# A change to a kernel

A Trainium2 kernel in Tile for eight cores. Each change is traced through the code before it is run; then its result is given, and at the end why.

## The reference

~~~python
import jax, jax.numpy as jnp
from jax import lax
import numpy as np
D_MODEL = 2048
BATCH = 1
SEQ = 512
DEPTH = 1
D_RWKV = D_MODEL // 2
D_POOL = D_MODEL - D_RWKV
HEAD_SIZE = 64
N_HEADS = D_RWKV // HEAD_SIZE
DECAY_LORA = 64
ICLR_LORA = 64
VRES_LORA = 32
POOL_WINDOWS = (2, 4, 8, 16)
N_POOL_GROUPS = len(POOL_WINDOWS)
POOL_GROUP_DIM = D_POOL // N_POOL_GROUPS
D_PLE = 256
N_SHIFT = 3 * D_RWKV + DECAY_LORA + ICLR_LORA
N_IN = N_SHIFT + D_RWKV + 2 * D_POOL
RMS_EPS = 1e-6
GN_EPS = 64e-5
KK_EPS = 1e-12
kernel_name = "hybrid_rwkv7_multiscale_pool_trunk"
def rms_norm(x, g):
    xf = x.astype(jnp.float32)
    y = xf * lax.rsqrt(jnp.mean(xf * xf, axis=-1, keepdims=True) + RMS_EPS)
    return (y * g.astype(jnp.float32)).astype(x.dtype)
def token_shift(s):
    return jnp.pad(s, ((0, 0), (1, 0), (0, 0)))[:, :-1]
def wkv7_scan(r, w, k, v, kk, a):
    B, T, H, N = r.shape
    def step(S, inp):
        r_t, w_t, k_t, v_t, kk_t, a_t = inp
        sa = jnp.einsum('bhvk,bhk->bhv', S, -kk_t)
        S = (S * w_t[:, :, None, :]
             + sa[..., None] * (kk_t * a_t)[:, :, None, :]
             + v_t[..., None] * k_t[:, :, None, :])
        y_t = jnp.einsum('bhvk,bhk->bhv', S, r_t)
        return S, y_t
    xs = tuple(jnp.moveaxis(t, 1, 0) for t in (r, w, k, v, kk, a))
    S0 = jnp.zeros((B, H, N, N), jnp.float32)
    _, ys = lax.scan(step, S0, xs)
    return jnp.moveaxis(ys, 0, 1)
def head_group_norm(y, w, b):
    B, T, H, N = y.shape
    mean = jnp.mean(y, axis=-1, keepdims=True)
    var = jnp.mean(jnp.square(y - mean), axis=-1, keepdims=True)
    yn = (y - mean) * lax.rsqrt(var + GN_EPS)
    return yn.reshape(B, T, H * N) * w.astype(jnp.float32) + b.astype(jnp.float32)
def causal_multiscale_pool(u):
    B, T, _ = u.shape
    ug = u.astype(jnp.float32).reshape(B, T, N_POOL_GROUPS, POOL_GROUP_DIM)
    c = jnp.cumsum(ug, axis=1)
    pos = jnp.arange(1, T + 1, dtype=jnp.float32)
    means = []
    for g, win in enumerate(POOL_WINDOWS):
        cg = c[:, :, g]
        prev = jnp.pad(cg, ((0, 0), (win, 0), (0, 0)))[:, :T]
        cnt = jnp.minimum(pos, jnp.float32(win))
        means.append((cg - prev) / cnt[None, :, None])
    mean = jnp.stack(means, axis=2)
    return mean - ug
def setup_float32(seed: int = 0) -> dict:
    key = jax.random.key(0)
    ks = jax.random.split(key, 24)
    f32 = jnp.float32
    nrm = lambda k, s, sc: jax.random.normal(k, s, f32) * sc
    L = DEPTH
    return {
        "x": nrm(ks[0], (BATCH, SEQ, D_MODEL), 1.0),
        "p": nrm(ks[1], (DEPTH, BATCH, SEQ, D_PLE), 1.0),
        "norm_g": 1.0 + nrm(ks[2], (L, D_MODEL), 0.02),
        "w_in": nrm(ks[3], (L, D_MODEL, N_IN), D_MODEL ** -0.5),
        "mu": jax.random.uniform(ks[4], (L, N_SHIFT), f32),
        "w0": jax.random.uniform(ks[5], (L, D_RWKV), f32, minval=-6.0, maxval=1.0),
        "w_up": nrm(ks[6], (L, DECAY_LORA, D_RWKV), 0.1 * DECAY_LORA ** -0.5),
        "a0": nrm(ks[7], (L, D_RWKV), 0.1),
        "a_up": nrm(ks[8], (L, ICLR_LORA, D_RWKV), 0.1 * ICLR_LORA ** -0.5),
        "v0": nrm(ks[9], (L - 1, D_RWKV), 0.1),
        "v_down": nrm(ks[10], (L - 1, D_RWKV, VRES_LORA), D_RWKV ** -0.5),
        "v_up": nrm(ks[11], (L - 1, VRES_LORA, D_RWKV), 0.5 * VRES_LORA ** -0.5),
        "k_k": 0.85 + nrm(ks[12], (L, D_RWKV), 0.02),
        "k_a": 1.0 + nrm(ks[13], (L, D_RWKV), 0.02),
        "r_k": nrm(ks[14], (L, N_HEADS, HEAD_SIZE), 0.1),
        "ln_w": 1.0 + nrm(ks[15], (L, D_RWKV), 0.02),
        "ln_b": nrm(ks[16], (L, D_RWKV), 0.01),
        "w_pool": nrm(ks[17], (L, N_POOL_GROUPS, POOL_GROUP_DIM, POOL_GROUP_DIM), POOL_GROUP_DIM ** -0.5),
        "pool_scale": 0.5 + nrm(ks[18], (L, D_POOL), 0.05),
        "w_out": nrm(ks[19], (L, D_MODEL, D_MODEL), D_MODEL ** -0.5),
        "w_ple": nrm(ks[20], (L, D_PLE, D_MODEL), D_PLE ** -0.5),
        "w_pg": nrm(ks[21], (L, D_MODEL, D_MODEL), D_MODEL ** -0.5),
        "b_pg": nrm(ks[22], (L, D_MODEL), 0.01),
        "final_g": 1.0 + nrm(ks[23], (D_MODEL,), 0.02),
    }
def reference_float32(x, p, norm_g, w_in, mu, w0, w_up, a0, a_up, v0, v_down, v_up, k_k, k_a, r_k,
              ln_w, ln_b, w_pool, pool_scale, w_out, w_ple, w_pg, b_pg, final_g):
    B, T, _ = x.shape
    dt = x.dtype
    f32 = jnp.float32
    v_first = None
    o1 = D_RWKV
    o2 = 2 * D_RWKV
    o3 = 3 * D_RWKV
    o4 = o3 + DECAY_LORA
    for i in range(DEPTH):
        h = rms_norm(x, norm_g[i])
        z = jnp.einsum('btd,dn->btn', h, w_in[i])
        zs = z[..., :N_SHIFT]
        g_rwkv = z[..., N_SHIFT:N_SHIFT + D_RWKV]
        u = z[..., N_SHIFT + D_RWKV:N_SHIFT + D_RWKV + D_POOL]
        g_pool = z[..., N_SHIFT + D_RWKV + D_POOL:]
        zs = zs + (token_shift(zs) - zs) * mu[i]
        r = zs[..., :o1]
        k = zs[..., o1:o2]
        v = zs[..., o2:o3]
        wd = zs[..., o3:o4]
        ad = zs[..., o4:]
        w_loglog = -jax.nn.softplus(-(w0[i] + jnp.tanh(wd) @ w_up[i])) - 0.5
        decay = jnp.exp(-jnp.exp(w_loglog.astype(f32)))
        a = jax.nn.sigmoid(a0[i] + ad @ a_up[i])
        if i == 0:
            v_first = v
        else:
            nu = jax.nn.sigmoid(v0[i - 1] + (v @ v_down[i - 1]) @ v_up[i - 1])
            v = v + (v_first - v) * nu
        kk = (k * k_k[i]).astype(f32).reshape(B, T, N_HEADS, HEAD_SIZE)
        kk = kk / jnp.maximum(jnp.linalg.norm(kk, axis=-1, keepdims=True), KK_EPS)
        k = k * (1.0 + (a - 1.0) * k_a[i])
        rh = r.astype(f32).reshape(B, T, N_HEADS, HEAD_SIZE)
        kh = k.astype(f32).reshape(B, T, N_HEADS, HEAD_SIZE)
        vh = v.astype(f32).reshape(B, T, N_HEADS, HEAD_SIZE)
        ah = a.astype(f32).reshape(B, T, N_HEADS, HEAD_SIZE)
        wh = decay.reshape(B, T, N_HEADS, HEAD_SIZE)
        y = wkv7_scan(rh, wh, kh, vh, kk, ah)
        y = head_group_norm(y, ln_w[i], ln_b[i])
        bonus = jnp.sum(rh * kh * r_k[i].astype(f32), axis=-1, keepdims=True) * vh
        y_rwkv = (y + bonus.reshape(B, T, D_RWKV)).astype(dt) * jax.nn.silu(g_rwkv)
        d = causal_multiscale_pool(u).astype(dt)
        y_pool = jnp.einsum('btgc,gcd->btgd', d, w_pool[i]).reshape(B, T, D_POOL)
        y_pool = y_pool * pool_scale[i] * jax.nn.silu(g_pool)
        y_mix = jnp.concatenate([y_rwkv, y_pool], axis=-1)
        x = x + jnp.einsum('btc,cd->btd', y_mix, w_out[i])
        gate = jax.nn.sigmoid(jnp.einsum('btd,de->bte', x, w_pg[i]) + b_pg[i])
        x = x + gate * jnp.einsum('btq,qd->btd', p[i], w_ple[i])
    return rms_norm(x, final_g)
_drawn_inputs = setup_float32
def setup_float32(seed=0):
    import zlib
    import numpy as np
    out = dict(_drawn_inputs(seed))
    spreads = {}
    factors = {'norm_g': 3.573,
     'w_up': 52.104,
     'a0': 3.607,
     'a_up': 3.809,
     'k_k': 200.0,
     'k_a': 7.509,
     'ln_w': 64.0,
     'ln_b': 200.0,
     'pool_scale': 21.985,
     'b_pg': 200.0,
     'final_g': 23.773,
     'p': 8.0,
     'w_ple': 8.0,
     'w_pg': 8.0}
    for name, (base, spread) in spreads.items():
        noise = np.random.default_rng([zlib.crc32(name.encode()), seed]).standard_normal(out[name].shape)
        drawn = base * np.exp(spread * noise) if base else spread * noise
        out[name] = __import__('jax').numpy.asarray(drawn.astype(out[name].dtype))
    for name, factor in factors.items():
        out[name] = (out[name] * factor).astype(out[name].dtype)
    return out
def setup_inputs():
    return {k: jnp.asarray(v).astype(jnp.bfloat16) for k, v in setup_float32(0).items()}
def reference(**inputs):
    out = reference_float32(**{k: v.astype(jnp.float32) for k, v in inputs.items()})
    return jax.tree.map(lambda v: v.astype(jnp.bfloat16), out)
~~~

## The kernel

This version passes the check below. Parts that the changes do not touch are left out, as marked.

~~~python
import math
import ml_dtypes
import numpy as np
import concourse.bass as bass
from concourse import mybir
BF = mybir.dt.bfloat16
F32 = mybir.dt.float32
ACT = mybir.ActivationFunctionType
ALU = mybir.AluOpType
C8 = ("core_a", "core_b", "hbm")
SYNC = mybir.DependencyInfo(mybir.DependencyClass.Sync, mybir.DependencyReason.DATA)
def input_shard_spec():
# ... lines 13 to 32 left out
LEVELS = (2, 4, 8, 16, 32)
def _consts():
    i = np.arange(128)
    row, col = i[:, None], i[None, :]
# ... lines 37 to 67 left out
def kernel(tc, ins, outs):
    nc = tc.nc
    V, S, G, P, Y = nc.vector, nc.scalar, nc.gpsimd, nc.tensor, nc.sync
    off, cst_np = _consts()
    ncst = cst_np.shape[1]
    cst_d = nc.inline_tensor(cst_np)
    band_d = nc.inline_tensor(_bands())
    out = outs[0]
    w_in = ins["w_in"][0].rearrange("(a p) n -> p a n", p=128)
# ... lines 77 to 79 left out
    ) as ps:
        def T(shape, dt, name):
            return sb.tile(shape, dt, name=name)
        def zt(name):
            return ps.tile([128, 512], F32, name=name, tag="z", bufs=2)
        def at(name):
            return ps.tile([128, 512], F32, name=name, tag="a", bufs=3)
        def trt(name):
# ... lines 88 to 105 stand in the diff
                sem = next(sem_iter)
# ... lines 107 to 136 stand in the diff
            pi = {n: i for i, n in enumerate(names)}
            for i, base in enumerate((0, 1024, 2048)):
                Y.dma_start(out=prow[i : i + 1, :], in_=ins["mu"][0:1, bass.ds(pid * 128 + base, 128)])
            G.dma_start(out=prow[3:4, :], in_=ins["mu"][0:1, 3072:3200])
# ... lines 141 to 146 stand in the diff
            G.memset(aup[0:64, :], 0.0)
            G.dma_start(out=wup[0:64, :], in_=ins["w_up"][0])
            G.dma_start(out=aup[64:128, :], in_=ins["a_up"][0])
# ... lines 150 to 228 stand in the diff
            V.tensor_copy(out=pc[:, 0:12], in_=pp[:, 0:12])
            def col(n):
                return pc[:, pi[n] : pi[n] + 1]
            pd = T([128, 16], F32, "pd")
            V.tensor_scalar(out=pd[:, 0:4], in0=pc[:, 0:4], scalar1=-1.0, scalar2=1.0, op0=ALU.mult, op1=ALU.add)
            V.tensor_scalar(out=pd[:, 4:6], in0=pc[:, 4:6], scalar1=0.5, scalar2=None, op0=ALU.mult)
            V.tensor_scalar(out=pd[:, 6:7], in0=col("k_a"), scalar1=0.5, scalar2=None, op0=ALU.mult)
# ... lines 236 to 247 left out
            S.copy(out=pT[:].rearrange("p a t -> p (a t)"), in_=ptp[:, 0:128])
            def zmm(acc, w, low=False):
                for kk in range(16):
                    if low and kk:
                        for k0 in range(kk - 1, kk + kk // 15):
                            P.matmul(
                                acc[:, 0:1], lhsT=w[:, KT[k0], :], rhs=hlg[:, 0, k0 : k0 + 1], start=False, stop=False
# ... lines 255 to 279 stand in the diff
            S.activation(out=rn[:], in_=rn[:], func=ACT.Ln, scale=65536.0)
            S.activation(out=rn[:], in_=rn[:], func=ACT.Exp, scale=-0.5, bias=lnb[:])
            kkn = T([128, 512], BF, "kkn")
            V.scalar_tensor_tensor(out=kkn[:], in0=k_s[:], scalar=col("k_k"), in1=rn[:], op0=ALU.mult, op1=ALU.mult)
            lz = at("lz")
            for kk in range(16):
                if kk == 15:
                    for k0 in range(16):
# ... lines 288 to 294 stand in the diff
            lzf = lzg[:].rearrange("p r t -> p (r t)")
            lt1 = wk.tile([128, 512], F32, name="lt1", tag="t1")
            V.tensor_scalar(out=lt1[:], in0=lzf, scalar1=pd[:, 3:4], scalar2=None, op0=ALU.mult)
            V.scalar_tensor_tensor(
                out=lt1[:, 1:512], in0=lzf[:, 0:511], scalar=pc[:, 3:4], in1=lt1[:, 1:512], op0=ALU.mult, op1=ALU.add
# ... lines 300 to 313 left out
            f0 = T([128, 1], F32, "f0")
            S.activation(out=f0[:], in_=pa0[:, 0:1], func=ACT.Tanh, scale=0.5, bias=pd[:, 5:6])
            V.tensor_scalar(out=f0[:], in0=f0[:], scalar1=pd[:, 6:7], scalar2=pd[:, 7:8], op0=ALU.mult, op1=ALU.add)
            V.tensor_scalar(out=f0[:], in0=f0[:], scalar1=k0f[:], scalar2=None, op0=ALU.mult)
            th = wk.tile([128, 512], F32, name="th", tag="th")
            S.activation(out=th[:], in_=pw[:], func=ACT.Tanh, scale=0.5, bias=pd[:, 4:5])
            V.tensor_scalar(out=th[:], in0=th[:], scalar1=1.0, scalar2=None, op0=ALU.add)
# ... lines 321 to 327 stand in the diff
            )
            eP = T([128, 8, 65], F32, "eP")
            G.memset(eP[:, :, 0:1], 1.0)
            sc3 = sc[:].rearrange("p (c t) -> p c t", c=8)
            S.activation(out=eP[:, :, 1:65], in_=sc3, func=ACT.Exp, scale=-CS)
            eN = T([128, 512], F32, "eN")
            S.activation(out=eN[:], in_=sc[:], func=ACT.Exp, scale=CS)
# ... lines 335 to 349 left out
            V.tensor_tensor(
                out=al[:], in0=kkn[:].rearrange("p (c t) -> p c t", c=8), in1=eP[:, :, 0:64], op=ALU.mult
# ... lines 352 to 365 stand in the diff
            )
            ar = T([128, 4, 2, 2, 128], BF, "ar")
            G.memset(ar[:], 0.0)
            for h in range(2):
                hs = slice(h * 64, h * 64 + 64)
                V.tensor_copy(out=ar[hs, :, h, 0, :], in_=al[hs].rearrange("p (w c) t -> p w (c t)", w=4))
                V.tensor_copy(out=ar[hs, :, h, 1, :], in_=rt[hs].rearrange("p (w c) t -> p w (c t)", w=4))
            rkm = T([128, 512], BF, "rkm")
# ... lines 374 to 380 stand in the diff
            V.tensor_tensor(out=bv[:], in0=bon[:], in1=v_s[:], op=ALU.mult)
            V.tensor_scalar(out=bv[:], in0=bv[:], scalar1=col("ln_b"), scalar2=None, op0=ALU.add)
            b_tc = T([128, 4, 2, 128], BF, "b_tc")
            k_tc = T([128, 4, 2, 128], BF, "k_tc")
            G.memset(b_tc[:], 0.0)
            G.memset(k_tc[:], 0.0)
# ... lines 387 to 392 left out
            for src, dst in ((bt, b_tc), (kt_, k_tc)):
# ... lines 394 to 396 left out
                for c in range(2):
                    cs = slice(c * 64, c * 64 + 64)
# ... lines 399 to 416 left out
            def mask(n):
                return C(n).unsqueeze(1).broadcast_to([128, 4, 128])
            R1 = T([128, 2, 4, 128], BF, "R1")
            Z = T([128, 2, 4, 128], BF, "Z")
            X = T([128, 2, 4, 128], BF, "X")
            H = T([128, 2, 4, 128], BF, "H")
# ... lines 423 to 429 stand in the diff
                    m2 = lambda n: C(n).unsqueeze(1).broadcast_to([128, 2, 128])
                    gb_ = at("gb_")
# ... lines 432 to 439 left out
                    gk_ = at("gk_")
# ... lines 441 to 445 left out
                    g4 = gk_[:].rearrange("p (h a t) -> p h a t", h=2, a=2)
# ... lines 447 to 453 stand in the diff
                xt_ = trt("xt_")
                for b in range(4):
                    P.transpose(xt_[:, b * 128 : (b + 1) * 128], Z[:, hf, b], C("ident"))
                S.copy(out=X[:, hf], in_=blocks(xt_[:, 0:512]))
                av = at("av")
                for b in range(4):
                    w, h = 2 * hf + b // 2, b % 2
                    P.matmul(
                        av[:, b * 64 : (b + 1) * 64], lhsT=ak[:, hf, b], rhs=vt[:, w, h], start=True, stop=True
                    )
                S.copy(
# ... lines 465 to 472 stand in the diff
                    V.tensor_tensor(out=H[:, hf], in0=blocks(lx[:]), in1=mask("h%d" % s), op=ALU.mult)
                    zn = at("zn")
                    for b in range(4):
                        P.matmul(zn[:, b * 128 : (b + 1) * 128], lhsT=H[:, hf, b], rhs=Z[:, hf, b], start=True, stop=True)
                    if s != LEVELS[-1]:
                        xn = at("xn")
                        for b in range(4):
                            P.matmul(
                                xn[:, b * 128 : (b + 1) * 128], lhsT=Z[:, hf, b], rhs=H[:, hf, b], start=True, stop=True
                            )
                        S.copy(out=X[:, hf], in_=blocks(xn[:]))
                    V.tensor_copy(out=Z[:, hf], in_=blocks(zn[:]))
            Qp = T([128, 4, 3, 64], BF, "Qp")
# ... lines 486 to 492 stand in the diff
                    P.matmul(
                        wu[:, b * 128 : (b + 1) * 128], lhsT=Z[:, hf, b],
# ... lines 495 to 497 left out
                S.mul(out=wz[:, 2 * hf : 2 * hf + 2, 0::3, :], in_=w5[:, :, :, 0, :], mul=-1.0)
                S.mul(out=wp[:, 2 * hf : 2 * hf + 2], in_=w5[:, :, :, 0, :], mul=-1.0)
# ... lines 500 to 514 left out
                mp = at("mp")
                for b in range(4):
                    w, c = 2 * hf + b // 2, b % 2
                    P.matmul(mp[:, b * 128 : (b + 1) * 128], lhsT=C("ident"), rhs=C("ident"), start=True, stop=False)
                    P.matmul(
                        mp[:, b * 128 : (b + 1) * 128], lhsT=wp[:, w].rearrange("p h f -> p (h f)"), rhs=b_tc[:, w, c],
# ... lines 521 to 575 stand in the diff
                    P.matmul(cp[:], lhsT=k_tc[:, w, ci], rhs=vt[:, w].rearrange("p h f -> p (h f)"), start=False, stop=(c == 0))
                    if c:
                        P.matmul(cp[:], lhsT=Mt[:, c], rhs=ST[:, c], start=False, stop=True)
                    V.scalar_tensor_tensor(
                        out=ST[:, c + 1], in0=cp[:], scalar=eP[:, c, 64:65], in1=C("ones"), op0=ALU.mult, op1=ALU.mult
# ... lines 581 to 586 left out
                for h in range(2):
                    o_ = yps[:, h * 64 : h * 64 + 64]
# ... lines 589 to 594 left out
                ws = slice(w * 128, (w + 1) * 128)
# ... lines 596 to 609 left out
                ytp = trt("ytp")
                P.transpose(ytp[:, 0:128], yn[:], C("ident"))
                rg = wk.tile([128, 128], F32, name="rg", tag="rg")
                V.scalar_tensor_tensor(
                    out=rg[:], in0=ytp[:, 0:128], scalar=col("ln_w"), in1=bv[:, ws], op0=ALU.mult, op1=ALU.add
                )
# ... lines 616 to 663 stand in the diff
                    out=gt[:], in0=gt[:], scalar=1.0, in1=ple[:, w, :], op0=ALU.add, op1=ALU.mult
# ... lines 665 to 679 stand in the diff
~~~

## The check

Each version is built for the chip and then run in the instruction-level simulator with its race detector on. The run must end, and the outputs must be finite and agree with the reference within bounds. A version can fail by a data race, a semaphore race, a deadlock, NaN or inf, wrong values, a read of memory that it has not written, or a refusal by the build. The simulator fills memory that was never written with NaN and refuses most reads of bytes that still belong to an earlier tile. Tile gives a tile its slot at its first write; tiles of one tag take their slots in the order in which the code first writes them, while other ready work may be reordered; a deadlock over slots is found when the kernel is built. The race detector takes semaphore waits and drains, with what follows from them, as order. Queue order serves between TensorE's matmuls and transposes, except in the row-tile case below; on another engine it does not order a compute instruction's write after an earlier compute instruction's read, whatever the distance. It also counts as data races, when nothing orders them, two engines on one PSUM bank and 32-partition quadrant, reads included; two matmuls from different row tiles of one tiling mode into one bank and quadrant; and two Pool instructions in which different Q7 cores both read or both write the same 16 partitions, the cores being counted from each operand's start partition. A wait on an engine's compute instruction covers its earlier compute instructions. Most reads of SBUF or PSUM bytes last written under another tensor's name are refused, padding included.

## Change 1, to the kernel above

~~~diff
--- before.py
+++ after.py
@@ -88,18 +88,20 @@
             return ps.tile([128, 1024], BF, name=name, tag="t", bufs=1)
         hg = T([128, 16, 512], BF, "hg")
         lzg = T([128, 8, 64], F32, "lzg")
+        rsg = T([128, 8, 64], F32, "rsg")
         pTg = T([128, 2, 512], BF, "pTg")
         xo = T([128, 2, 512], BF, "xo")
-        yg = T([128, 16, 512], BF, "yg")
-        ygp, ygr = yg[:, 0:8, :], yg[:, 8:16, :]
-        xg = hg[:].rearrange("p (r a) t -> p r a t", a=2)
-        fing = yg[:].rearrange("p (w b) (c f) -> p w (b c) f", w=4, c=2)
-        ssg = T([128, 4, 8], F32, "ssg")
+        ygr = T([128, 4, 8, 128], BF, "ygr")
+        yd = T([128, 18 * 512], BF, "yd")
+        ygp = yd[:, 0:4096].rearrange("p (r t) -> p r t", r=8)
+        dg = yd[:, 4096:].rearrange("p (r t) -> p r t", r=10)
+        fing = yd[:, 0:8256].rearrange("p (w r f) -> p w r f", w=4, r=8)
+        xg = hg[:].rearrange("p a t -> p (a t)").rearrange("p (w r a t) -> p w r a t", w=4, r=8, a=2)
         hlg = T([128, 8, 16], BF, "hlg")
         with tc.collective(
             replica_groups=[list(range(8))],
-            shared_outs=[t[:] for t in (hg, lzg, pTg, xo, yg, ssg, hlg)],
-            sems=16,
+            shared_outs=[t[:] for t in (hg, lzg, rsg, pTg, xo, ygr, yd, hlg)],
+            sems=24,
         ) as cc:
             sem_iter = iter(cc.sems)
             def bcast(dst, src, **kw):
@@ -107,30 +109,26 @@
                 inc = cc.remote_dma_broadcast_einops(dst, src, remote_sem=sem, **kw)
                 cc.wait_inc(sem, inc, acquire=[dst])
             xh = T([128, 1024], BF, "xh")
-            for a in range(2):
-                Y.dma_start(out=xh[a * 64 : (a + 1) * 64, :], in_=ins["x"][0, :, a * 1024 : (a + 1) * 1024])
+            Y.dma_start(out=xh[0:64, :], in_=ins["x"][0, :, 0:1024])
+            S.dma_start(out=xh[64:128, :], in_=ins["x"][0, :, 1024:2048])
             cst = T([128, ncst], BF, "cst")
             S.dma_start(out=cst[:, :128], in_=cst_d[:, :128])
-            gb = T([128, 1024], BF, "gb")
-            for a in range(2):
-                S.dma_start(
-                    out=gb[a * 64 : (a + 1) * 64, :],
-                    in_=ins["norm_g"][0:1, a * 1024 : (a + 1) * 1024].broadcast_to([64, 1024]),
-                )
-            S.dma_start(out=cst[:, 128:], in_=cst_d[:, 128:])
             gbr = T([128, 128], BF, "gbr")
             V.memset(gbr[:], 0.0)
-            G.dma_start(out=gbr[0:16, :], in_=ins["norm_g"][0].rearrange("(k p) -> k p", p=128))
+            S.dma_start(out=gbr[0:16, :], in_=ins["norm_g"][0].rearrange("(k p) -> k p", p=128))
             def C(name, w=128):
                 return cst[:, off[name] : off[name] + w]
-            pid = Y.partition_id()
-            def wload(name, col, n, dep=None):
-                w = sb.tile([128, 16, n], BF, name=name, tag="w%d" % n, bufs=4 if n == 128 else 1)
+            def wload(name, col, n=128, dep=None):
+                w = sb.tile([128, 16, n], BF, name=name, tag="w", bufs=5)
                 d = Y.dma_start(out=w[:], in_=w_in[:, :, bass.ds(col, n)])
                 if dep is not None:
                     tc.add_manual_dep(d.ins, dep.ins.name, SYNC, reason="after h is ready")
                 return w
-            w_k = wload("w_k", pid * 128 + 1024, 128)
+            w_l = sb.tile([128, 16, 128], BF, name="w_l", tag="w", bufs=5)
+            Y.dma_start(out=w_l[:], in_=w_in[:, :, 3072:3200])
+            pid = Y.partition_id()
+            pgrp = P.partition_id() >> 1
+            w_k = wload("w_k", pid * 128 + 1024)
             prow = T([128, 128], BF, "prow")
             V.memset(prow[:], 0.0)
             names = ["mu_r", "mu_k", "mu_v", "mu_l", "w0", "a0", "k_k", "k_a", "r_k", "ln_w", "ln_b", "pool_scale"]
@@ -141,6 +139,60 @@
             for n in names[4:]:
                 src = ins[n].rearrange("a b c -> a (b c)") if n == "r_k" else ins[n]
                 G.dma_start(out=prow[pi[n] : pi[n] + 1, :], in_=src[0:1, :])
+            KT = [(kk // 2) + 8 * (kk % 2) for kk in range(16)]
+            gpp = ps.tile([128, 128], BF, name="gpp", tag="y", bufs=1)
+            P.transpose(gpp[:, 0:128], gbr[:], C("ident"))
+            g0 = T([128, 16], F32, "g0")
+            V.tensor_copy(out=g0[:].rearrange("p (j a) -> p a j", a=2), in_=gpp[:, 0:16].rearrange("p (a j) -> p a j", a=2))
+            hT = T([128, 16, 64], BF, "hT")
+            xp = trt("xp")
+            for j in range(8):
+                P.transpose(xp[:, j * 128 : (j + 1) * 128], xh[:, j * 128 : (j + 1) * 128], C("ident"))
+            xp3 = xp[:].rearrange("p (k t) -> p k t", t=64)
+            for i in range(4):
+                ks = slice(4 * i, 4 * i + 4)
+                last = V.tensor_tensor(
+                    out=hT[:, ks, :], in0=xp3[:, ks, :], in1=g0[:, ks].unsqueeze(2).broadcast_to([128, 4, 64]),
+                    op=ALU.mult,
+                )
+                bcast(
+                    hg[:, ks, :].rearrange("p k (r t) -> p k r t", r=8), hT[:, ks, :], repeat="R p k t -> S p k R t"
+                )
+            h0 = T([128, 16], F32, "h0")
+            h0lo = T([128, 16], BF, "h0lo")
+            V.tensor_tensor(out=h0[:], in0=xp3[:, :, 0], in1=g0[:], op=ALU.mult)
+            V.tensor_tensor(out=h0lo[:], in0=h0[:], in1=hT[:, :, 0], op=ALU.subtract)
+            bcast(hlg[:], h0lo[:], repeat="R p k -> S p R k")
+            S.dma_start(out=cst[:, 128:], in_=cst_d[:, 128:])
+            mhalf = T([128, 4], F32, "mhalf")
+            G.memset(mhalf[:], -0.5)
+            sqj = wk.tile([128, 1024], BF, name="sqj", tag="th")
+            ssx = T([128, 2], F32, "ssx")
+            S.activation(out=sqj[:], in_=xh[:], func=ACT.Square, accum_out=ssx[:, 0:1])
+            pairf = T([128, 128], F32, "pairf")
+            G.tensor_copy(out=pairf[:], in_=C("pair"))
+            e0f = T([128, 1], F32, "e0f")
+            G.tensor_copy(out=e0f[:], in_=C("ident", 1))
+            onesf = T([128, 128], F32, "onesf")
+            G.memset(onesf[:], 1.0)
+            sst = ps.tile([128, 128], F32, name="sst", tag="y", bufs=1)
+            P.matmul(sst[:, 0:1], lhsT=pairf[:], rhs=ssx[:, 0:1], start=True, stop=True)
+            rs = T([128, 1], F32, "rs")
+            V.tensor_scalar(out=rs[:], in0=sst[:, 0:1], scalar1=1.0 / 2048, scalar2=1e-6, op0=ALU.mult, op1=ALU.add)
+            G.tensor_tensor(out=rs[:], in0=rs[:], in1=mhalf[:, 0:1], op=ALU.pow)
+            rsd = T([128, 64], F32, "rsd")
+            V.tensor_scalar(out=rsd[:], in0=C("ident", 64), scalar1=rs[:], scalar2=None, op0=ALU.mult)
+            rsp = ps.tile([128, 128], F32, name="rsp", tag="y", bufs=1)
+            P.matmul(rsp[:, 0:64], lhsT=onesf[:], rhs=rsd[:], start=True, stop=True)
+            rso = T([128, 64], F32, "rso")
+            V.tensor_copy(out=rso[:], in_=rsp[:, 0:64])
+            bcast(rsg[:], rso[:], repeat="R p t -> S p R t")
+            rsf = rsg[:].rearrange("p r t -> p (r t)")
+            w_r = wload("w_r", pid * 128, 128, last)
+            w_v = wload("w_v", pid * 128 + 2048, 128, last)
+            w_g = wload("w_g", pid * 128 + 3200, 128, last)
+            w_u = wload("w_u", pid * 128 + 4224, 128, last)
+            w_gp = wload("w_gp", pid * 128 + 5248, 128, last)
             wup = T([128, 128], BF, "wup")
             aup = T([128, 128], BF, "aup")
             G.memset(wup[64:128, :], 0.0)
@@ -150,79 +202,24 @@
             ph = T([128, 128], BF, "ph")
             for a in range(2):
                 G.dma_start(out=ph[a * 64 : (a + 1) * 64, :], in_=ins["p"][0, 0, :, a * 128 : (a + 1) * 128])
-            mhalf = T([128, 4], F32, "mhalf")
-            G.memset(mhalf[:], -0.5)
-            sqj = T([128, 1024], BF, "sqj")
-            ssx = T([128, 2], F32, "ssx")
-            S.activation(out=sqj[:], in_=xh[:], func=ACT.Square, accum_out=ssx[:, 0:1])
-            pairf = T([128, 128], F32, "pairf")
-            V.tensor_copy(out=pairf[:], in_=C("pair"))
-            sst = at("sst")
-            P.matmul(sst[:, 0:1], lhsT=pairf[:], rhs=ssx[:, 0:1], start=True, stop=True)
-            rs = T([128, 1], F32, "rs")
-            V.tensor_scalar(out=rs[:], in0=sst[:, 0:1], scalar1=1.0 / 2048, scalar2=1e-6, op0=ALU.mult, op1=ALU.add)
-            G.tensor_tensor(out=rs[:], in0=rs[:], in1=mhalf[:, 0:1], op=ALU.pow)
-            hh = T([128, 1024], BF, "hh")
-            V.scalar_tensor_tensor(out=hh[:], in0=xh[:], scalar=rs[:], in1=gb[:], op0=ALU.mult, op1=ALU.mult)
-            hT = T([128, 16, 64], BF, "hT")
-            hp = trt("hp")
-            for j in range(8):
-                P.transpose(hp[:, j * 128 : (j + 1) * 128], hh[:, j * 128 : (j + 1) * 128], C("ident"))
-            for i in range(4):
-                dst = hT[:, 4 * i : 4 * i + 4, :].rearrange("p a t -> p (a t)")
-                src = hp[:, i * 256 : (i + 1) * 256]
-                if i % 2 == 0:
-                    last = V.tensor_copy(out=dst, in_=src)
-                else:
-                    last = S.copy(out=dst, in_=src)
-                bcast(
-                    hg[:, 4 * i : 4 * i + 4, :].rearrange("p k (r t) -> p k r t", r=8),
-                    hT[:, 4 * i : 4 * i + 4, :],
-                    repeat="R p k t -> S p k R t",
-                )
-            r0f = T([128, 128], F32, "r0f")
-            G.tensor_copy(out=r0f[:], in_=C("row0"))
-            rs0 = at("rs0")
-            P.matmul(rs0[:, 0:1], lhsT=r0f[:], rhs=rs[:], start=True, stop=True)
-            h0 = T([128, 16], F32, "h0")
-            h0lo = T([128, 16], BF, "h0lo")
-            xp = trt("xp")
-            for j in range(8):
-                P.transpose(xp[:, j * 128 : (j + 1) * 128], xh[:, j * 128 : (j + 1) * 128], C("ident"))
-            x0 = xp[:].rearrange("p (k t) -> p k t", t=64)[:, :, 0]
-            gpp = ps.tile([128, 128], BF, name="gpp", tag="y", bufs=1)
-            P.transpose(gpp[:, 0:128], gbr[:], C("ident"))
-            rs0s = T([128, 1], F32, "rs0s")
-            V.tensor_copy(out=rs0s[:], in_=rs0[:, 0:1])
-            g0 = T([128, 16], F32, "g0")
-            V.tensor_copy(out=g0[:].rearrange("p (j a) -> p a j", a=2), in_=gpp[:, 0:16].rearrange("p (a j) -> p a j", a=2))
-            V.scalar_tensor_tensor(out=h0[:], in0=x0, scalar=rs0s[:], in1=g0[:], op0=ALU.mult, op1=ALU.mult)
-            V.tensor_tensor(out=h0lo[:], in0=h0[:], in1=hT[:, :, 0], op=ALU.subtract)
-            bcast(hlg[:], h0lo[:], repeat="R p k -> S p R k")
-            KT = [(kk // 2) + 8 * (kk % 2) for kk in range(16)]
-            w_l = wload("w_l", 3072, 128, last)
-            w_r = wload("w_r", pid * 128, 128, last)
-            w_v = wload("w_v", pid * 128 + 2048, 128, last)
-            w_u = wload("w_u", (pid >> 1) * 256 + 4224, 256, last)
-            w_gp = wload("w_gp", pid * 128 + 5248, 128, last)
-            w_g = wload("w_g", pid * 128 + 3200, 128, last)
+            def late(eng, dst, src):
+                d = eng.dma_start(out=dst, in_=src)
+                tc.add_manual_dep(d.ins, last.ins.name, SYNC, reason="after h is ready")
             band = T([128, 3, 128], BF, "band")
-            Y.dma_start(
-                out=band[:].rearrange("p a b -> p (a b)"), in_=band_d[bass.ds((pid >> 1) * 128, 128), :]
-            )
+            late(Y, band[:].rearrange("p a b -> p (a b)"), band_d[bass.ds((pid >> 1) * 128, 128), :])
             wpl = T([128, 2, 128], BF, "wpl")
-            Y.dma_start(out=wpl[:], in_=ins["w_pool"][0, 0].rearrange("(a p) n -> p a n", p=128))
+            late(Y, wpl[:], ins["w_pool"][0, 0].rearrange("(a p) n -> p a n", p=128))
             wo = T([128, 16, 256], BF, "wo")
-            Y.dma_start(out=wo[:], in_=ins["w_out"][0].rearrange("(a p) n -> p a n", p=128))
+            late(Y, wo[:], ins["w_out"][0].rearrange("(a p) n -> p a n", p=128))
             wpg = T([128, 16, 256], BF, "wpg")
-            Y.dma_start(out=wpg[:], in_=ins["w_pg"][0].rearrange("(a p) n -> p a n", p=128))
+            late(Y, wpg[:], ins["w_pg"][0].rearrange("(a p) n -> p a n", p=128))
             wple = T([128, 2, 256], BF, "wple")
-            Y.dma_start(out=wple[:], in_=ins["w_ple"][0].rearrange("(a p) n -> p a n", p=128))
+            late(Y, wple[:], ins["w_ple"][0].rearrange("(a p) n -> p a n", p=128))
             bpg = T([128, 256], BF, "bpg")
             G.memset(bpg[:], 0.0)
-            Y.dma_start(out=bpg[0:1, :], in_=ins["b_pg"][0:1, :])
+            late(Y, bpg[0:1, :], ins["b_pg"][0:1, :])
             fgb = T([128, 256], BF, "fgb")
-            Y.dma_start(out=fgb[:], in_=ins["final_g"][:].unsqueeze(0).broadcast_to([128, 256]))
+            late(Y, fgb[:], ins["final_g"][:].unsqueeze(0).broadcast_to([128, 256]))
             pp = trt("pp")
             P.transpose(pp[:, 0:128], prow[:], C("ident"))
             pc = T([128, 16], F32, "pc")
@@ -255,25 +252,36 @@
                             )
                     P.matmul(acc[:], lhsT=w[:, KT[kk], :], rhs=hg[:, kk, :], start=(kk == 0), stop=(kk == 15))
             def shift(acc, mi, name):
+                zz = wk.tile([128, 513], F32, name="zz_" + name, tag="zz")
                 t1 = wk.tile([128, 512], F32, name="t1_" + name, tag="t1")
                 o = T([128, 512], BF, name)
-                S.activation(out=t1[:], in_=acc, func=ACT.Copy, scale=pd[:, mi : mi + 1])
-                S.activation(out=o[:, 0:1], in_=acc[:, 0:1], func=ACT.Copy, scale=pd[:, mi : mi + 1])
+                G.memset(zz[:, 0:1], 0.0)
+                V.tensor_tensor(out=zz[:, 1:513], in0=acc, in1=rsf, op=ALU.mult)
+                S.activation(out=t1[:], in_=zz[:, 1:513], func=ACT.Copy, scale=pd[:, mi : mi + 1])
                 V.scalar_tensor_tensor(
-                    out=o[:, 1:512], in0=acc[:, 0:511], scalar=pc[:, mi : mi + 1], in1=t1[:, 1:512],
-                    op0=ALU.mult, op1=ALU.add,
-                )
+                    out=o[:], in0=zz[:, 0:512], scalar=pc[:, mi : mi + 1], in1=t1[:], op0=ALU.mult, op1=ALU.add
+                )
+                return o, t1
+            def gate(w, name):
+                acc = zt("z" + name)
+                zmm(acc, w)
+                zz = wk.tile([128, 513], F32, name="zz_" + name, tag="zz")
+                V.tensor_tensor(out=zz[:, 0:512], in0=acc[:], in1=rsf, op=ALU.mult)
+                th_ = wk.tile([128, 512], F32, name="th_" + name, tag="th")
+                S.activation(out=th_[:], in_=zz[:, 0:512], func=ACT.Tanh, scale=0.5)
+                o = T([128, 512], F32, name)
+                V.scalar_tensor_tensor(out=o[:], in0=th_[:], scalar=1.0, in1=zz[:, 0:512], op0=ALU.add, op1=ALU.mult)
                 return o
             zk = zt("zk")
             zmm(zk, w_k, True)
+            k_s, t1 = shift(zk[:], 1, "k_s")
             k0f = T([128, 1], F32, "k0f")
-            V.tensor_scalar(out=k0f[:], in0=zk[:, 0:1], scalar1=pd[:, 1:2], scalar2=None, op0=ALU.mult)
-            k_s = shift(zk[:], 1, "k_s")
+            V.tensor_copy(out=k0f[:], in_=t1[:, 0:1])
             sqk = T([128, 512], BF, "sqk")
             S.activation(out=sqk[:], in_=k_s[:], func=ACT.Square, scale=col("k_k"))
             ssk = at("ssk")
             P.matmul(ssk[:], lhsT=C("ones"), rhs=sqk[:], start=True, stop=True)
-            rn = T([128, 512], F32, "rn")
+            rn = wk.tile([128, 512], F32, name="rn", tag="th")
             lnb = T([128, 1], F32, "lnb")
             G.memset(lnb[:], 8.0 * math.log(2.0))
             V.tensor_scalar(out=rn[:], in0=ssk[:], scalar1=1e-24, scalar2=None, op0=ALU.max)
@@ -288,7 +296,7 @@
                         P.matmul(lz[:, 0:1], lhsT=w_l[:, KT[k0], :], rhs=h0lo[:, k0 : k0 + 1], start=False, stop=False)
                 P.matmul(lz[:, 0:64], lhsT=w_l[:, KT[kk], :], rhs=hT[:, kk, :], start=(kk == 0), stop=(kk == 15))
             lzs = T([128, 64], F32, "lzs")
-            V.tensor_copy(out=lzs[:], in_=lz[:, 0:64])
+            V.tensor_tensor(out=lzs[:], in0=lz[:, 0:64], in1=rso[:], op=ALU.mult)
             bcast(lzg[:], lzs[:], repeat="R p t -> S p R t")
             bcast(xo[:].rearrange("p a (r t) -> p a r t", r=8), xT[:], rearrange="R p S a t -> S p a R t")
             bcast(pTg[:].rearrange("p a (r t) -> p a r t", r=8), pT[:], repeat="R p a t -> S p a R t")
@@ -321,7 +329,7 @@
             smask = T([128, 8, 64], BF, "smask")
             G.memset(smask[:], 1.0)
             G.memset(smask[:, :, 0:1], 0.0)
-            sc = T([128, 512], F32, "sc")
+            sc = wk.tile([128, 512], F32, name="sc", tag="t1")
             V.tensor_tensor_scan(
                 out=sc[:], data0=smask[:].rearrange("p c t -> p (c t)"), data1=th[:], initial=0.0,
                 op0=ALU.mult, op1=ALU.add,
@@ -352,14 +360,14 @@
             )
             zr = zt("zr")
             zmm(zr, w_r, True)
-            V.scalar_tensor_tensor(
-                out=f0[:], in0=zr[:, 0:1], scalar=pd[:, 0:1], in1=f0[:], op0=ALU.mult, op1=ALU.mult
-            )
+            r_s, t1 = shift(zr[:], 0, "r_s")
+            V.tensor_tensor(out=f0[:], in0=t1[:, 0:1], in1=f0[:], op=ALU.mult)
             hsel = T([128, 2], F32, "hsel")
             G.tensor_copy(out=hsel[:], in_=C("ones")[:, 0::64])
             rk0 = ps.tile([128, 128], F32, name="rk0", tag="y", bufs=1)
             P.matmul(rk0[0:1, 0:2], lhsT=f0[:], rhs=hsel[:], start=True, stop=True)
-            r_s = shift(zr[:], 0, "r_s")
+            d0 = T([128, 2], F32, "d0")
+            V.tensor_copy(out=d0[0:1, :], in_=rk0[0:1, 0:2])
             rt = T([128, 8, 64], BF, "rt")
             V.tensor_tensor(
                 out=rt[:], in0=r_s[:].rearrange("p (c t) -> p c t", c=8), in1=eP[:, :, 1:65], op=ALU.mult
@@ -374,7 +382,7 @@
             V.tensor_tensor(out=rkm[:], in0=r_s[:], in1=km[:], op=ALU.mult)
             zv = zt("zv")
             zmm(zv, w_v)
-            v_s = shift(zv[:], 2, "v_s")
+            v_s, t1 = shift(zv[:], 2, "v_s")
             bon = at("bon")
             P.matmul(bon[:], lhsT=rkb[:], rhs=rkm[:], start=True, stop=True)
             bv = T([128, 512], F32, "bv")
@@ -423,7 +431,7 @@
             qb = T([128, 2, 4, 128], BF, "qb")
             ak = T([128, 2, 4, 128], BF, "ak")
             qk = T([128, 2, 4, 128], BF, "qk")
-            for hf in range(2):
+            def gram(hf):
                 for lo in range(2):
                     w = 2 * hf + lo
                     sl = slice(2 * lo, 2 * lo + 2)
@@ -447,7 +455,7 @@
                     V.tensor_tensor(out=ak[:, hf, sl, :], in0=g4[:, :, 0, :], in1=m2("mstrict"), op=ALU.mult)
                     V.tensor_tensor(out=qk[:, hf, sl, :], in0=g4[:, :, 1, :], in1=m2("mincl"), op=ALU.mult)
                 if hf == 0:
-                    V.tensor_copy(out=qk[0:1, 0, 0:2, 0], in_=rk0[0:1, 0:2])
+                    V.tensor_copy(out=qk[0:1, 0, 0:2, 0], in_=d0[0:1, :])
                 V.tensor_tensor(out=Z[:, hf], in0=R1[:, hf], in1=mask("m1"), op=ALU.mult)
                 V.tensor_tensor(out=Z[:, hf], in0=Z[:, hf], in1=mask("ident"), op=ALU.add)
                 V.tensor_tensor(out=R1[:, hf], in0=R1[:, hf], in1=mask("ident"), op=ALU.add)
@@ -465,8 +473,8 @@
                     out=al_tb[:, 2 * hf : 2 * hf + 2, :, 1, :],
                     in_=av[:, 0:256].rearrange("p (w h f) -> p w h f", w=2, h=2),
                 )
-            for s in LEVELS:
-                for hf in range(2):
+            def solve(hf):
+                for s in LEVELS:
                     lx = at("lx")
                     for b in range(4):
                         P.matmul(lx[:, b * 128 : (b + 1) * 128], lhsT=R1[:, hf, b], rhs=X[:, hf, b], start=True, stop=True)
@@ -486,7 +494,7 @@
             G.memset(Qp[:], 0.0)
             Mt = T([128, 8, 128], BF, "Mt")
             rtf = rt[:].rearrange("p c t -> p (c t)")
-            for hf in range(2):
+            def operators(hf):
                 wu = at("wu")
                 for b in range(4):
                     w, h = 2 * hf + b // 2, b % 2
@@ -521,55 +529,12 @@
                         start=False, stop=True,
                     )
                 V.tensor_tensor(out=Mt[:, 4 * hf : 4 * hf + 4, :], in0=blocks(mp[:]), in1=mask("ones"), op=ALU.mult)
-            zg = zt("zg")
-            zmm(zg, w_g)
-            thg = wk.tile([128, 512], F32, name="thg", tag="th")
-            S.activation(out=thg[:], in_=zg[:], func=ACT.Tanh, scale=0.5)
-            sg2 = T([128, 512], F32, "sg2")
-            V.scalar_tensor_tensor(out=sg2[:], in0=thg[:], scalar=1.0, in1=zg[:], op0=ALU.add, op1=ALU.mult)
-            utm = T([128, 4, 256], BF, "utm")
-            for w2 in range(2):
-                zu = zt("zu")
-                for q in range(2):
-                    w = 2 * w2 + q
-                    for kk in range(16):
-                        P.matmul(
-                            zu[:, q * 256 : (q + 1) * 256], lhsT=hg[:, kk, w * 128 : (w + 1) * 128],
-                            rhs=w_u[:, KT[kk], :], start=(kk == 0), stop=(kk == 15),
-                        )
-                S.copy(
-                    out=utm[:, 2 * w2 : 2 * w2 + 2, :].rearrange("p a b -> p (a b)"), in_=zu[:]
-                )
-            zgp = zt("zgp")
-            zmm(zgp, w_gp)
-            thp = wk.tile([128, 512], F32, name="thp", tag="th")
-            S.activation(out=thp[:], in_=zgp[:], func=ACT.Tanh, scale=0.5)
-            sp2 = T([128, 512], F32, "sp2")
-            V.scalar_tensor_tensor(out=sp2[:], in0=thp[:], scalar=1.0, in1=zgp[:], op0=ALU.add, op1=ALU.mult)
-            dT = T([128, 2, 512], BF, "dT")
-            for ct in range(2):
-                dp = zt("dp")
-                cs = slice(ct * 128, ct * 128 + 128)
-                for w in range(4):
-                    o_ = dp[:, w * 128 : (w + 1) * 128]
-                    P.matmul(o_, lhsT=utm[:, w, cs], rhs=band[:, min(w, 1), :], start=True, stop=(w == 0))
-                    if w:
-                        P.matmul(o_, lhsT=utm[:, w - 1, cs], rhs=band[:, 2, :], start=False, stop=True)
-                S.copy(out=dT[:, ct, :], in_=dp[:])
-            yp = zt("yp")
-            for ct in range(2):
-                P.matmul(yp[:], lhsT=wpl[:, ct, :], rhs=dT[:, ct, :], start=(ct == 0), stop=(ct == 1))
-            ypm = T([128, 512], BF, "ypm")
-            V.scalar_tensor_tensor(out=ypm[:], in0=yp[:], scalar=pd[:, 8:9], in1=sp2[:], op0=ALU.mult, op1=ALU.mult)
-            bcast(ygp, ypm[:], repeat="R p t -> S p R t")
             ST = T([128, 8, 128], BF, "ST")
             yrm = T([128, 512], BF, "yrm")
             G.memset(ST[:, 0], 0.0)
-            for w in range(4):
+            def chain(w):
                 hf, lo = w // 2, w % 2
-                for c in (2 * w, 2 * w + 1):
-                    if c == 7:
-                        break
+                for c in (2 * w, 2 * w + 1)[: 1 if w == 3 else 2]:
                     cp = ps.tile([128, 128], F32, name="cp", tag="c", bufs=1)
                     ci = c % 2
                     P.matmul(cp[:], lhsT=b_tc[:, w, ci], rhs=ut[:, w].rearrange("p h f -> p (h f)"), start=True, stop=False)
@@ -616,48 +581,98 @@
                 V.scalar_tensor_tensor(
                     out=yrm[:, ws], in0=rg[:], scalar=0.5, in1=sg2[:, ws], op0=ALU.mult, op1=ALU.mult
                 )
-            bcast(ygr, yrm[:], repeat="R p t -> S p R t")
-            xn = T([128, 2, 512], BF, "xnT")
-            for ct in range(2):
-                cs = slice(ct * 128, ct * 128 + 128)
+                bcast(ygr[:, w], yrm[:, ws], repeat="R p t -> S p R t")
+            def pool_u():
+                utm = T([128, 4, 128], BF, "utm")
+                rcp = ps.tile([128, 128], F32, name="rcp", tag="y", bufs=1)
+                for w in range(4):
+                    P.matmul(
+                        rcp[:, w : w + 1], lhsT=rsf[:, w * 128 : (w + 1) * 128], rhs=e0f[:], start=True, stop=True
+                    )
+                rsc = T([128, 4], F32, "rsc")
+                V.tensor_copy(out=rsc[:], in_=rcp[:, 0:4])
+                zu = zt("zu")
+                for w in range(4):
+                    for kk in range(16):
+                        P.matmul(
+                            zu[:, w * 128 : (w + 1) * 128], lhsT=hg[:, kk, w * 128 : (w + 1) * 128],
+                            rhs=w_u[:, KT[kk], :], start=(kk == 0), stop=(kk == 15),
+                        )
+                for w in range(4):
+                    S.activation(
+                        out=utm[:, w, :], in_=zu[:, w * 128 : (w + 1) * 128], func=ACT.Copy, scale=rsc[:, w : w + 1]
+                    )
+                dT = T([128, 512], BF, "dT")
+                dp = zt("dp")
+                for w in range(4):
+                    o_ = dp[:, w * 128 : (w + 1) * 128]
+                    P.matmul(o_, lhsT=utm[:, w, :], rhs=band[:, min(w, 1), :], start=True, stop=(w == 0))
+                    if w:
+                        P.matmul(o_, lhsT=utm[:, w - 1, :], rhs=band[:, 2, :], start=False, stop=True)
+                S.copy(out=dT[:], in_=dp[:])
+                bcast(dg[:, 0:8, :], dT[:], repeat="R p t -> S p R t")
+            def pool_y(sp2):
+                yp = zt("yp")
+                for ct in range(2):
+                    P.matmul(
+                        yp[:], lhsT=wpl[:, ct, :], rhs=dg[:, bass.ds(pgrp * 2 + ct, 1), :].rearrange("p a t -> p (a t)"),
+                        start=(ct == 0), stop=(ct == 1),
+                    )
+                ypm = T([128, 512], BF, "ypm")
+                V.scalar_tensor_tensor(
+                    out=ypm[:], in0=yp[:], scalar=pd[:, 8:9], in1=sp2[:], op0=ALU.mult, op1=ALU.mult
+                )
+                bcast(ygp, ypm[:], repeat="R p t -> S p R t")
+            xpool = T([128, 2, 512], F32, "xpool")
+            ple = T([128, 4, 256], F32, "ple")
+            def out_pool():
+                for ct in range(2):
+                    acc = zt("oacc")
+                    for k in range(8):
+                        P.matmul(
+                            acc[:], lhsT=wo[:, 8 + k, ct * 128 : ct * 128 + 128], rhs=ygp[:, k, :],
+                            start=(k == 0), stop=(k == 7),
+                        )
+                    V.tensor_tensor(out=xpool[:, ct, :], in0=acc[:], in1=xo[:, ct, :], op=ALU.add)
+            def per_layer():
+                for w2 in range(2):
+                    pps = at("pps")
+                    for q in range(2):
+                        w = 2 * w2 + q
+                        for a in range(2):
+                            P.matmul(
+                                pps[:, q * 256 : (q + 1) * 256], lhsT=pTg[:, a, w * 128 : (w + 1) * 128],
+                                rhs=wple[:, a, :], start=(a == 0), stop=(a == 1),
+                            )
+                    S.mul(out=ple[:, 2 * w2 : 2 * w2 + 2, :].rearrange("p a b -> p (a b)"), in_=pps[:], mul=0.5)
+            xn = T([128, 4, 2, 128], BF, "xnT")
+            xtm = T([128, 4, 256], BF, "xtm")
+            def out_rwkv(w):
                 acc = zt("oacc")
-                for k in range(8):
-                    P.matmul(acc[:], lhsT=wo[:, 8 + k, cs], rhs=ygp[:, k, :], start=(k == 0), stop=False)
-                for k in range(8):
-                    P.matmul(acc[:], lhsT=wo[:, k, cs], rhs=ygr[:, k, :], start=False, stop=(k == 7))
-                V.tensor_tensor(out=xn[:, ct, :], in0=acc[:], in1=xo[:, ct, :], op=ALU.add)
-            bcast(xg, xn[:], repeat="R p a t -> S p R a t")
-            xtm = T([128, 4, 256], F32, "xtm")
-            xtp = trt("xtp")
-            for w in range(4):
                 for ct in range(2):
-                    i = w * 2 + ct
-                    P.transpose(
-                        xtp[:, i * 128 : (i + 1) * 128], xn[:, ct, w * 128 : (w + 1) * 128], C("ident")
-                    )
-            S.copy(out=xtm[:].rearrange("p a b -> p (a b)"), in_=xtp[:])
-            ple = T([128, 4, 256], F32, "ple")
-            for w2 in range(2):
-                pps = at("pps")
-                for q in range(2):
-                    w = 2 * w2 + q
-                    for a in range(2):
+                    for k in range(8):
                         P.matmul(
-                            pps[:, q * 256 : (q + 1) * 256], lhsT=pTg[:, a, w * 128 : (w + 1) * 128],
-                            rhs=wple[:, a, :], start=(a == 0), stop=(a == 1),
+                            acc[:, ct * 128 : ct * 128 + 128], lhsT=wo[:, k, ct * 128 : ct * 128 + 128],
+                            rhs=ygr[:, w, k, :], start=(k == 0), stop=(k == 7),
                         )
-                S.mul(out=ple[:, 2 * w2 : 2 * w2 + 2, :].rearrange("p a b -> p (a b)"), in_=pps[:], mul=0.5)
-            fo = T([128, 4, 256], BF, "fo")
-            sso = T([128, 4], F32, "sso")
-            for w in range(4):
+                V.tensor_tensor(
+                    out=xn[:, w], in0=acc[:, 0:256].rearrange("p (c t) -> p c t", c=2),
+                    in1=xpool[:, :, w * 128 : (w + 1) * 128], op=ALU.add,
+                )
+                bcast(xg[:, w], xn[:, w], repeat="R p a t -> S p R a t")
+                xtp = trt("xtp")
+                for ct in range(2):
+                    P.transpose(xtp[:, ct * 128 : (ct + 1) * 128], xn[:, w, ct, :], C("ident"))
+                S.copy(out=xtm[:, w, :], in_=xtp[:, 0:256])
+            fof = T([128, 4, 129], F32, "fof")
+            fo = fof[:].rearrange("p w f -> p (w f)").bitcast(BF).rearrange("p (w f) -> p w f", w=4)
+            ssf = yd[:, 0:8256].bitcast(F32).rearrange("p (w r f) -> p w r f", w=4, r=8)
+            def gate_ple(w):
                 acc = zt("gacc")
                 a_ = acc[:, 0:256]
                 P.matmul(a_, lhsT=C("row0"), rhs=bpg[:], start=True, stop=False)
                 for kt in range(16):
-                    P.matmul(
-                        a_, lhsT=xg[:, kt // 2, kt % 2, w * 128 : (w + 1) * 128], rhs=wpg[:, kt, :],
-                        start=False, stop=(kt == 15),
-                    )
+                    P.matmul(a_, lhsT=xg[:, w, kt // 2, kt % 2, :], rhs=wpg[:, kt, :], start=False, stop=(kt == 15))
                 gt = wk.tile([128, 256], F32, name="gt", tag="gt")
                 S.activation(out=gt[:], in_=a_, func=ACT.Tanh, scale=0.5)
                 V.scalar_tensor_tensor(
@@ -665,15 +680,37 @@
                 )
                 V.tensor_tensor(out=gt[:], in0=gt[:], in1=xtm[:, w, :], op=ALU.add)
                 jk = wk.tile([128, 256], BF, name="jk", tag="jk")
-                S.activation(out=jk[:], in_=gt[:], func=ACT.Square, accum_out=sso[:, w : w + 1])
-                V.tensor_tensor(out=fo[:, w, :], in0=gt[:], in1=fgb[:], op=ALU.mult)
-                bcast(fing[:, w], fo[:, w], repeat="R p f -> S p R f")
-            bcast(ssg[:].rearrange("p w r -> p r w"), sso[:], repeat="R p w -> S p R w")
-            st = T([128, 4], F32, "st")
-            V.tensor_reduce(out=st[:], in_=ssg[:], axis=mybir.AxisListType.X, op=ALU.add)
-            V.tensor_scalar(out=st[:], in0=st[:], scalar1=1.0 / 2048, scalar2=1e-6, op0=ALU.mult, op1=ALU.add)
-            G.tensor_tensor(out=st[:], in0=st[:], in1=mhalf[:], op=ALU.pow)
+                S.activation(out=jk[:], in_=gt[:], func=ACT.Square, accum_out=fof[:, w, 128:129])
+                V.tensor_tensor(out=fo[:, w, 0:256], in0=gt[:], in1=fgb[:], op=ALU.mult)
+                bcast(ssf[:, w], fof[:, w], repeat="R p f -> S p R f")
+            def finish(w):
+                st = wk.tile([128, 1], F32, name="st", tag="st")
+                V.tensor_reduce(out=st[:], in_=ssf[:, w, :, 128], axis=mybir.AxisListType.X, op=ALU.add)
+                V.tensor_scalar(out=st[:], in0=st[:], scalar1=1.0 / 2048, scalar2=1e-6, op0=ALU.mult, op1=ALU.add)
+                G.tensor_tensor(out=st[:], in0=st[:], in1=mhalf[:, 0:1], op=ALU.pow)
+                fw = fing[:, w, :, 0:256]
+                V.tensor_scalar(out=fw, in0=fw, scalar1=st[:], scalar2=None, op0=ALU.mult)
+                (Y if w % 2 == 0 else S).dma_start(
+                    out=out[0, w * 128 : (w + 1) * 128, :].rearrange("t (r f) -> t r f", r=8), in_=fw
+                )
+            sg2 = gate(w_g, "sg2")
+            gram(0)
+            solve(0)
+            operators(0)
+            chain(0)
+            chain(1)
+            gram(1)
+            solve(1)
+            operators(1)
+            chain(2)
+            chain(3)
+            pool_u()
+            sp2 = gate(w_gp, "sp2")
+            pool_y(sp2)
+            out_pool()
+            per_layer()
             for w in range(4):
-                src = fing[:, w].rearrange("p r f -> p (r f)")
-                V.tensor_scalar(out=src, in0=src, scalar1=st[:, w : w + 1], scalar2=None, op0=ALU.mult)
-                (Y if w % 2 == 0 else S).dma_start(out=out[0, w * 128 : (w + 1) * 128, :], in_=src)
+                out_rwkv(w)
+            for w in range(4):
+                gate_ple(w)
+                finish(w)
~~~

### Trace

1. The diff, hunk by hunk.
 - Shared tiles: `rsg` is new. `yg` becomes `ygr` [128,4,8,128] plus `yd` [128,9216], with views `ygp`, `dg` and `fing`. `xg` is reordered over `hg`, `ssg` goes, and `sems` rises from 16 to 24.
 - Loads: `gb` goes and the `xh` halves split over two queues. Tag `w` has 5 slots for seven tiles. `pgrp` is a TensorE register.
 - Front end: `hT` is now x times g without the row scale. `rs` goes through `sst` and `rsp` (PSUM tag `y`) to `rso` and `rsg`.
 - `late` ties the remaining loads to `last`.
 - `shift` and `gate` scale by `rsf` through `zz`; `rn`, `sqj` and `sc` move to shared `wk` tags.
 - `lzs` is scaled by `rso`, and `d0` takes `rk0` out of PSUM.
 - The loops become `gram`, `solve`, `operators` and `chain`. Pool, output and final stages become functions, with per-window broadcasts.

2. View sizes. `ygp` is 8*512 = 4096 elements; `dg` is 9216-4096 = 5120 = 10*512. `fing` is 4*8*258 = 8256, and `ssf` is 4128 fp32 = 4*8*129. `xg` is 4*8*2*128 = 8192 = 16*512. All fit.

3. Are there enough semaphores? `bcast` takes one per call: hg 4, hlg 1, rsg 1, lzg 1, xo 1, pTg 1, ygr 4, dg 1, ygp 1, xg 4, ssf 4. That is 23 against `sems=24`, so the iterator does not run out and no semaphore serves twice.

4. Does the unscaled front end give the same numbers? Column j*128+a*64+t of `xp` holds feature block 8a+j, and index k = 2j+a. `g0` is laid out as `"p (j a) -> p a j"`, so `g0[:, 2j+a]` is the gain of block 8a+j. `hT` multiplies matching blocks. RMS scaling is per token and commutes with the projection, so multiplying by `rsf` after `zmm` is exact in algebra. `h0lo = h0 - hT[:, :, 0]` carries the rounding remainder in the same unscaled units.

5. Row scales. `rs` sits on partition a*64+t. `rsd` is the first 64 identity columns times `rs`, so only partitions 0..63 contribute. With `onesf` as `lhsT`, `rsp[q, t]` is rs[t] on every partition q. `rsg` collects eight ranks, hence `rsf` is [128,512] by token. `rcp` column w is `rsf[:, w*128:...]` transposed times `e0f`, a one on partition 0, giving one scale per token partition. Both agree with their uses.

6. Constants: `C("pair")` is read after `S.dma_start(out=cst[:, 128:]...)`, which now stands just above. The transposes before it use only `C("ident")`, which the first 128 columns must hold. The lines of `_consts` are left out, but the old code loaded that slice separately first as well; nothing printed contradicts it.

7. `shift`: `zz[:,0:1]` is zeroed and 1:513 is written, so `in0=zz[:, 0:512]` is the token-shifted row with zero at token 0. Every byte read is written under that name. `gate` writes and reads 0:512 only. `k0f` and `f0` take `t1[:, 0:1]`, which is z0 times pd: the old value.

8. Can tag `w` lock up? First writes run w_l, w_k, w_r, w_v, w_g; w_u then needs one of their slots to come free, and w_gp another. The last reader of w_l is the `lz` loop, which reads local `hT` and `h0lo`; its tile comes after `ssk` in tag `a`, so it also follows `zk` and needs `rsf`, broadcast before those loads. The last reader of w_k is `zk`, which needs `hg` and `hlg`, broadcast before those loads. Neither waits on a load queued behind w_u or w_gp, such as `wo` or `band`. No cycle.

9. PSUM slots: z 2, a 3, t 1, y 1, c 1 make eight banks. In tag `y`, gpp, sst, rsp, pa0 and rk0 are each read into SBUF before the next is needed; `d0` now frees rk0 before the chain. rcp comes after the window tiles and is read into `rsc`. In tag `z`, zu feeds utm, which feeds dp, then the gate, then yp: each tile depends only on earlier ones.

10. The `wk` tags: `th` serves sqj, rn, th and th_; `t1` serves t1_k_s, lt1, sc, t1_r_s, t1_v_s. Readers of each precede, in dependency, nothing that needs the next tile first: `k0f` reads t1_k_s at once, and eP and eN read sc before r is needed. Some readers of sc may be in left-out lines; no printed line makes one depend on r.

11. `pool_u`: core i now computes 128 pool channels at `pid*128 + 4224`, using band pid>>1. `dg` row r is core r's d. `pool_y` reads rows `pgrp*2+ct`, at most 3*2+1 = 7, inside the eight written rows and the ten declared. Group pid>>1 owns channels 256g..256g+255, cores 2g and 2g+1, and `wpl[:, ct]` matches. Accumulation groups in zu, rcp and oacc are opened and closed one after another, so a later `start=True` clears the bank's bits only after the earlier sum is done, consistent with the Trainium skill's PSUM rules. The zu readers follow all zu matmuls in the code, so Tile's bank tracking keeps them apart.

12. Does a remote write of `xg` hit `hg` while it is still being read? Core B sends `xn[:, w]` after its `xpool`, which needs `ygp` from core A, and after `ygr[:, w]` from A. A's `ypm` needs sp2 (last w_gp read of `hg`) and its own dT (all zu reads). A's `yrm` needs sg2 and the k, r, v results. So every `hg` read on A lies before A's sends, and B's write comes after them.

13. Does `ssf` overrun `ygp` or `dg`? It covers elements 0..8255: all of `ygp` and `dg` rows 0..7. B sends `fof[:, w]` after `gate_ple(w)`, which reads `xg[:, w]` from every core. A's `xn[:, w]` follows both halves of A's `xpool`, which ended A's `ygp` reads; those needed A's `ygp` arrivals from all cores, after A's `yp` read `dg`. The dg and ygp arrivals are acquired before that too. Ordered.

14. Packing. `fof` rows are 129 words: `fo[:, w, 0:256]` fills words 0..127 and `accum_out` word 128. The broadcast moves fp32 words into fp32, so no cast. `finish` reduces `ssf[:, w, :, 128]` over eight ranks, then scales `fing[:, w, :, 0:256]` in place, the same bytes of the same tensor `yd`. The scaling follows the reduce through `st`, so word 128 and the payload stay consistent. The output view [128,8,256] matches.

15. Engine rules. Every new GpSimd operand (`pairf`, `e0f`, `onesf`, `zz`, `st`) is in SBUF and starts at partition 0; no VectorE instruction takes two PSUM inputs (`xp3` with `g0`, `acc` with `rsf`). Two-input SBUF operands start in one quadrant. The matmul `rhs` with a register offset steps partitions only through dim 0.

16. Reordered functions: `sg2` is assigned before `chain(0)`. `chain` slices to one step for w = 3, the old break at c = 7. `chain(1)` leaves `ST[:, 4]` before `chain(2)` needs it. `gram(1)` and `operators(1)` precede windows 2 and 3. Space: `yd` and `ygr` add 10 KiB, `xpool` 4, `rsg` 2 and the `zz` buffers about 4, against w 4, gb and hh 4, and rn, sc and sqj; the growth is small.

17. No fault was found. The riskiest access is the remote write of `ssf` over `ygp` and `dg`; it is closed by `in1=xpool[:, :, w * 128 : (w + 1) * 128]`, which puts each core's `xn` send after its last reads there. What remains uncertain is the builder's treatment of the bitcast views and the register slice. The forecast is a pass.

Verdict before the run: it passes the check (chance of passing: 77 in 100).

### Result

The version passed the check.

## Why change 1 passed

A near version produced NaN or inf:

~~~text
concourse.bass_interp.WorkerFailure: Worker process crashed during simulation: 2 (exit code 1), 3 (exit code 1), 5 (exit code 1), 6 (exit code 1), 7 (exit code 1), 8 (exit code 1)
Worker 2 raised bass_rust.NonfiniteError: fo_539 has 1 nan elements, 0.0030281007751937986%
(The other workers' errors are in this exception's `raised`, and on stderr.)
~~~

From that version to this one:

~~~diff
--- before.py
+++ after.py
@@ -665,6 +665,7 @@
                     P.transpose(xtp[:, ct * 128 : (ct + 1) * 128], xn[:, w, ct, :], C("ident"))
                 S.copy(out=xtm[:, w, :], in_=xtp[:, 0:256])
-            fo = T([128, 4, 258], BF, "fo")
-            fof = fo[:].rearrange("p w f -> p (w f)").bitcast(F32).rearrange("p (w f) -> p w f", w=4)
+            fof = T([128, 4, 129], F32, "fof")
+            fo = fof[:].rearrange("p w f -> p (w f)").bitcast(BF).rearrange("p (w f) -> p w f", w=4)
+            ssf = yd[:, 0:8256].bitcast(F32).rearrange("p (w r f) -> p w r f", w=4, r=8)
             def gate_ple(w):
                 acc = zt("gacc")
@@ -682,6 +683,5 @@
                 S.activation(out=jk[:], in_=gt[:], func=ACT.Square, accum_out=fof[:, w, 128:129])
                 V.tensor_tensor(out=fo[:, w, 0:256], in0=gt[:], in1=fgb[:], op=ALU.mult)
-                bcast(fing[:, w], fo[:, w], repeat="R p f -> S p R f")
-            ssf = yd[:, 0:8256].bitcast(F32).rearrange("p (w r f) -> p w r f", w=4, r=8)
+                bcast(ssf[:, w], fof[:, w], repeat="R p f -> S p R f")
             def finish(w):
                 st = wk.tile([128, 1], F32, name="st", tag="st")
~~~

The riskiest spot is the packed row in which `fof[:, w, 128:129]` carries an fp32 sum of squares beside 256 bf16 values. In the near version the tile was `fo = T([128, 4, 258], BF, "fo")`, and `bcast(fing[:, w], fo[:, w], ...)` read it as bf16. An fp32 sum seen as bf16 is two 16-bit halves, and the low half is arbitrary mantissa bits. Where those have an all-ones bf16 exponent and a nonzero fraction, that element is a NaN.

The message fits: `fo_539 has 1 nan elements, 0.0030281007751937986%` is one in 33024, and 128*258 = 33024 is one window of `fo`. Which element it was is not named, but only the low half of a sum is left. The same lines make the payload in the version that passed, where it reaches finite outputs, and the high half of a finite fp32 carries its exponent and is finite as bf16.

Here `fof = T([128, 4, 129], F32, "fof")` and `bcast(ssf[:, w], fof[:, w], ...)` move the row as 129 fp32 words. The sum is then an ordinary finite number. A payload pair read as fp32 takes its exponent from one finite bf16 value, so it is finite too. `finish` reads word 128 through `ssf` and the payload through `fing[:, w, :, 0:256]`, which omits the two halves. The message shows a non-finite check and, by its count, one made in bf16 elements. That the check goes by the access's dtype fits the pass, in which the bf16 tile `yd` holds such sums and they are read through the fp32 view `ssf`.

On a chip. No chip run of this version is shown, and a pass in the simulator leaves that open.

The trace in hindsight. The forecast was right, and step 14 holds the deciding lines: it sees the fp32 words broadcast as fp32, but concludes only "so no cast" and does not ask what a bf16 view of the sum would contain. Step 17 names another access, `ssf` over `ygp` and `dg`; that ordering argument stands (steps 12 and 13), and the pass agrees with it. Recounts agree: 23 semaphores of 24, 4128 words, eight banks. Step 13's list is short: elements 8192..8255 are the first 64 of `dg` row 8, which `ssf` also covers and which nothing reads through `dg`. Step 6 rested on the left-out `_consts`, step 10 partly on left-out lines that might have held readers of `sc`; step 16's space view was not summed. The result settles these, and step 17's doubt over the bitcast views and register slice, for the build and the simulator.

To carry over. When a change packs fp32 values into a bf16 row, check at which dtype each transfer reads the bytes: the low half of a finite fp32 can be a bf16 NaN, while a pair of finite bf16 values read as fp32 stays finite.
